# A change to a kernel

A Trainium2 kernel in Tile. Each change is traced through the code before it is run; then its result is given, and at the end why.

## The inputs

From the reference program:

~~~python
D_MODEL = 2048
BATCH = 1
SEQ = 256
DEPTH = 2
N_A_LAYERS = DEPTH // 2
N_B_LAYERS = DEPTH - N_A_LAYERS
BLK = 128
ROPE_THETA = 500000.0
NORM_EPS = 1e-6
A_HEAD_DIM = 128
A_HEADS = D_MODEL // A_HEAD_DIM
A_ROT_DIM = A_HEAD_DIM // 4
A_GROUPS = ((128, 1), (512, 4), (2048, 16))
N_A_GROUPS = len(A_GROUPS)
A_GROUP_WIDTH = A_HEADS * A_HEAD_DIM
B_HEADS = D_MODEL // 128
B_NOPE_DIM = 128
B_ROPE_DIM = 64
B_V_DIM = 128
B_Q_LORA = 512
B_KV_LORA = 512
FFN_HIDDEN = -(-(8 * D_MODEL) // (3 * 256)) * 256
kernel_name = 'yoco_dilated_mla_hybrid'
_drawn_inputs = setup_inputs
def setup_inputs(seed: int = 0) -> dict:
    key = jax.random.key(seed)
    ks = jax.random.split(key, 16)
    def w(k, shape, fan_in):
        return jax.random.normal(k, shape, jnp.float32) * fan_in ** -0.5
    def gain(k, shape):
        return 1.0 + 0.02 * jax.random.normal(k, shape, jnp.float32)
    a_cols = N_A_GROUPS * 3 * A_GROUP_WIDTH
    return {
        'x': jax.random.normal(ks[0], (BATCH, SEQ, D_MODEL), jnp.float32),
        'attn_norm_g': gain(ks[1], (DEPTH, D_MODEL)),
        'ffn_norm_g': gain(ks[2], (DEPTH, D_MODEL)),
        'a_w_qkv': w(ks[3], (N_A_LAYERS, D_MODEL, a_cols), D_MODEL),
        'a_w_o': w(ks[4], (N_A_LAYERS, A_GROUP_WIDTH, D_MODEL), A_GROUP_WIDTH),
        'kv_norm_g': gain(ks[5], (D_MODEL,)),
        'b_w_kv_a': w(ks[6], (D_MODEL, B_KV_LORA + B_ROPE_DIM), D_MODEL),
        'b_kv_a_norm_g': gain(ks[7], (B_KV_LORA,)),
        'b_w_kv_b': w(ks[8], (B_KV_LORA, B_HEADS * (B_NOPE_DIM + B_V_DIM)), B_KV_LORA),
        'b_w_q_a': w(ks[9], (N_B_LAYERS, D_MODEL, B_Q_LORA), D_MODEL),
        'b_q_a_norm_g': gain(ks[10], (N_B_LAYERS, B_Q_LORA)),
        'b_w_q_b': w(ks[11], (N_B_LAYERS, B_Q_LORA, B_HEADS * (B_NOPE_DIM + B_ROPE_DIM)), B_Q_LORA),
        'b_w_o': w(ks[12], (N_B_LAYERS, B_HEADS * B_V_DIM, D_MODEL), B_HEADS * B_V_DIM),
        'ffn_w_gu': w(ks[13], (DEPTH, D_MODEL, 2 * FFN_HIDDEN), D_MODEL),
        'ffn_w_down': w(ks[14], (DEPTH, FFN_HIDDEN, D_MODEL), FFN_HIDDEN),
        'final_norm_g': gain(ks[15], (D_MODEL,)),
    }
def setup_inputs(seed=0):
    import zlib
    import numpy as np
    out = dict(_drawn_inputs(seed))
    spreads = {}
    factors = {'attn_norm_g': 6.712,
     'ffn_norm_g': 2.72,
     'kv_norm_g': 8.0,
     'b_kv_a_norm_g': 8.0,
     'b_q_a_norm_g': 8.0,
     'final_norm_g': 2.747}
    for name, (base, spread) in spreads.items():
        noise = np.random.default_rng([zlib.crc32(name.encode()), seed]).standard_normal(out[name].shape)
        drawn = base * np.exp(spread * noise) if base else spread * noise
        out[name] = __import__('jax').numpy.asarray(drawn.astype(out[name].dtype))
    for name, factor in factors.items():
        out[name] = (out[name] * factor).astype(out[name].dtype)
    return out
~~~

## The kernel

This version passes the check below.

~~~python
import math
from contextlib import ExitStack
import numpy as np
import concourse.bass as bass
import concourse.tile as tile
from concourse import mybir
from concourse._compat import with_exitstack
F32 = mybir.dt.float32
F32R = mybir.dt.float32r
I32 = mybir.dt.int32
AF = mybir.ActivationFunctionType
ALU = mybir.AluOpType
AX = mybir.AxisListType
P = 128
S = 256
NT = S // P
D = 2048
KD = D // P
HEADS = 16
A_GROUPS = ((128, 1), (512, 4), (2048, 16))
NG = len(A_GROUPS)
A_ROT = 32
THETA = 500000.0
EPS = 1e-6
LORA = 512
KL = LORA // P
ROPE = 64
NOPE = 128
QH = NOPE + ROPE
FF = 5632
KF = FF // P
NEG = -1e30
LAG_S, LAG_V = 2, 3
WARM = 10
FFN_PARTS = ((0, 16), (16, 16), (32, 12))
C_ID, C_MB, C_CB, C_SB = 0, 128, 512, 768
C_M0, C_M1, C_M2, C_CA, C_SA, C_END = 1024, 1536, 1792, 2048, 2304, 2560
SEVEN = (2, 4, 6)
SEVEN_A = (3, 6)
def shape_constants():
    c = np.zeros((P, C_END), np.float32)
    c[:, C_ID:C_ID + P] = np.eye(P, dtype=np.float32)
    def allowed(q, k, window, dil):
        dist = q - k
        return (dist >= 0) & (dist <= window) & (dist % dil == 0)
    def put(at, blocks):
        m = np.concatenate([allowed(q[:, None], k[None, :], w, d) for q, k, w, d in blocks], axis=1)
        c[:, at:at + m.shape[1]] = np.where(m, np.float32(0.0), np.float32(NEG))
    i = np.arange(P)
    par = (2 * i, 2 * i + 1)
    order = np.concatenate(par)
    put(C_M0, [(q, order, *A_GROUPS[0]) for q in par])
    put(C_M1, [(q, q, *A_GROUPS[1]) for q in par])
    put(C_M2, [(q, q, *A_GROUPS[2]) for q in par])
    put(C_MB, [(i, i, S, 1), (i + P, np.arange(S), S, 1)])
    def angles(dim):
        f = np.float32(THETA) ** (-np.arange(0, dim, 2, dtype=np.float32) / np.float32(dim))
        a = np.arange(S, dtype=np.float32)[:, None] * f.astype(np.float32)[None, :]
        return np.cos(a).T.astype(np.float32), np.sin(a).T.astype(np.float32)
    ca, sa = (t[:, order] for t in angles(A_ROT))
    c[:A_ROT, C_CA:C_CA + S] = np.concatenate([ca, ca], axis=0)
    c[:A_ROT, C_SA:C_SA + S] = np.concatenate([-sa, sa], axis=0)
    cb, sb = angles(ROPE)
    c[:, C_CB:C_CB + S] = np.concatenate([cb, cb, cb, cb], axis=0)
    c[:, C_SB:C_SB + S] = np.concatenate([-sb, sb, -sb, sb], axis=0)
    return c
class WeightStream:
    def __init__(self, nc, raw_pool, hl_pool, units, raw_bufs, ahead):
        self.nc, self.raw_pool, self.hl_pool, self.units = nc, raw_pool, hl_pool, units
        self.raw_bufs, self.ahead = raw_bufs, ahead
        self.raws, self.parts, self.sum_tiles = {}, {}, None
        self.n_raw = self.n_split = self.at = 0
    def load(self, upto):
        while self.n_raw < min(upto, len(self.units)):
            ap, _, form = self.units[self.n_raw]
            t = self.raw_pool.tile([P, 2048], F32, tag="raw", name="raw", bufs=self.raw_bufs)
            if form in ("eight", "seven"):
                v = t.rearrange("p (k n c) -> p k n c", n=2, c=512)
                for n in range(2):
                    self.nc.sync.dma_start(out=v[:, :, 1 - n, :], in_=ap[n])
                self.raws[self.n_raw] = t
                self.n_raw += 1
                continue
            _, nk, ncol = ap.shape
            v = t[:, :nk * ncol].rearrange("p (k c) -> p k c", c=ncol)
            self.nc.sync.dma_start(out=v, in_=ap)
            self.raws[self.n_raw] = v
            self.n_raw += 1
    def pieces(self, raw, hi, lo, form, gain):
        _, nk, ncol = raw.shape
        if form == "heads":
            for a, b, at in ((0, NOPE, 0), (NOPE, QH, 2 * NOPE)):
                src = raw.rearrange("p k (h e) -> p k h e", h=2)[:, :, :, a:b]
                dst = [t[:, :, at:at + 2 * (b - a)].rearrange("p k (h e) -> p k h e", h=2) for t in (hi, lo)]
                for hh in range(2):
                    yield src[:, :, hh, :], dst[0][:, :, hh, :], dst[1][:, :, hh, :], None
        elif gain is None:
            flat = lambda t: t.rearrange("p k c -> p (k c)")
            n = nk // 2
            for ks in (slice(0, n), slice(n, nk)):
                yield flat(raw[:, ks]), flat(hi[:, ks]), flat(lo[:, ks]), None
        else:
            for k in range(nk):
                src, dst = raw[:, k, :], [hi[:, k, :], lo[:, k, :]]
                if form == "dup":
                    src = src.unsqueeze(1).broadcast_to([P, 2, ncol])
                    dst = [t.rearrange("p (o c) -> p o c", o=2) for t in dst]
                yield src, dst[0], dst[1], gain[:, k:k + 1]
    def split(self, upto):
        nc = self.nc
        while self.n_split < min(upto, len(self.units)):
            self.load(self.n_split + 1)
            raw = self.raws.pop(self.n_split)
            _, gain, form = self.units[self.n_split]
            if form in ("eight", "seven"):
                self.parts[self.n_split] = self.split_blocks(raw, form)
                self.n_split += 1
                continue
            _, nk, ncol = raw.shape
            if form == "dup":
                ncol *= 2
            hi = self.hl_pool.tile([P, 2048], F32R, tag="hi", name="hi", bufs=self.ahead + 1)
            lo = self.hl_pool.tile([P, 2048], F32R, tag="lo", name="lo", bufs=self.ahead + 1)
            view = lambda t: t[:, :nk * ncol].rearrange("p (k c) -> p k c", c=ncol)
            hi, lo = view(hi), view(lo)
            for src, h, l, g in self.pieces(raw, hi, lo, form, gain):
                if g is None:
                    nc.scalar.copy(out=h, in_=src)
                    nc.vector.tensor_tensor(out=l, in0=src, in1=h.bitcast(F32), op=ALU.subtract)
                else:
                    nc.scalar.activation(out=h, in_=src, func=AF.Copy, scale=g)
                    nc.vector.scalar_tensor_tensor(out=l, in0=src, scalar=g, in1=h.bitcast(F32),
                                                   op0=ALU.mult, op1=ALU.subtract)
            self.parts[self.n_split] = (hi, lo)
            self.n_split += 1
    def halve(self, hi, lo, src):
        self.nc.scalar.copy(out=hi, in_=src)
        self.nc.vector.tensor_tensor(out=lo, in0=src, in1=hi.bitcast(F32), op=ALU.subtract)
    def split_blocks(self, raw, form):
        hi, lo = [self.hl_pool.tile([P, 2048], F32R, tag=n, name=n, bufs=self.ahead + 1) for n in ("hi", "lo")]
        blk = lambda t, i: t[:, i * 512:(i + 1) * 512]
        if form == "eight":
            for i in (slice(0, 1024), slice(1024, 2048)):
                self.halve(hi[:, i], lo[:, i], raw[:, i])
            return hi, lo
        i = slice(512, 2048)
        self.halve(hi[:, i], lo[:, i], raw[:, i])
        th, tl = self.sum_tiles()
        b12, b11, b22, b21 = [blk(raw, j) for j in range(4)]
        tt = self.nc.vector.tensor_tensor
        tt(out=b22, in0=b22, in1=b12, op=ALU.subtract)
        tt(out=b12, in0=b12, in1=b11, op=ALU.subtract)
        tt(out=b11, in0=b11, in1=b22, op=ALU.add)
        tt(out=b21, in0=b21, in1=b11, op=ALU.subtract)
        for i in (slice(0, 1024), slice(1024, 2048)):
            self.halve(th[:, i], tl[:, i], raw[:, i])
        return hi, lo, th, tl
    def remaining(self):
        return len(self.units) - self.at
    def next(self):
        self.split(self.at + self.ahead + 1)
        self.load(self.n_split + self.raw_bufs)
        got = self.parts.pop(self.at)
        self.at += 1
        return got
class Later:
    def __init__(self):
        self.now, self.items = 0, []
    def put(self, tiles, fn):
        self.items.append((self.now + tiles, fn))
    def tick(self):
        self.now += 1
        due = [fn for at, fn in self.items if at <= self.now]
        self.items = [i for i in self.items if i[0] > self.now]
        for fn in due:
            fn()
@with_exitstack
def kernel_body(ctx, tc, consts, x, attn_norm_g, ffn_norm_g, a_w_qkv, a_w_o, kv_norm_g,
                       b_w_kv_a, b_kv_a_norm_g, b_w_kv_b, b_w_q_a, b_q_a_norm_g, b_w_q_b, b_w_o,
                       ffn_w_gu, ffn_w_down, final_norm_g, out):
    nc = tc.nc
    mm = nc.tensor.matmul
    cpool = ctx.enter_context(tc.tile_pool(name="cpool", bufs=1))
    bigs = [ctx.enter_context(tc.tile_pool(name="big0", bufs=1))]
    rawp = ctx.enter_context(tc.tile_pool(name="rawp", bufs=3))
    hlp = ctx.enter_context(tc.tile_pool(name="hlp", bufs=3))
    small = ctx.enter_context(tc.tile_pool(name="small", bufs=2))
    tmp = ctx.enter_context(tc.tile_pool(name="tmp", bufs=2))
    ps_acc = ctx.enter_context(tc.tile_pool(name="ps_acc", bufs=2, space=bass.MemoryType.PSUM))
    ps_one = ctx.enter_context(tc.tile_pool(name="ps_one", bufs=4, space=bass.MemoryType.PSUM))
    def acc_tile():
        return ps_acc.tile([P, 2, 512], F32, tag="acc", name="acc")
    def bank():
        return ps_one.tile([P, 512], F32, tag="bank", name="bank")
    stage_a = ExitStack()
    a_pool = stage_a.enter_context(tc.tile_pool(name="stage_a", bufs=1))
    def big_tile(i, shape, dtype, name):
        return bigs[i].tile(shape, dtype, tag="big", name=name)
    ones = cpool.tile([P, P], F32, name="ones")
    nc.vector.memset(ones, 1.0)
    idle = bank()
    for _ in range(WARM):
        mm(out=idle[:, :P], lhsT=ones, rhs=ones, start=True, stop=True)
    ident = cpool.tile([P, P], F32, name="ident")
    nc.sync.dma_start(out=ident, in_=consts[:, C_ID:C_ID + P])
    def gain_cols(vec, name):
        n = vec.shape[0] // P
        row = tmp.tile([P, 2, S], F32, tag="t1", name=name + "_row")[:n, 0, :P]
        nc.scalar.dma_start(out=row, in_=vec.rearrange("(k p) -> k p", p=P))
        cols = cpool.tile([P, n], F32, name=name)
        def turn():
            ps = bank()
            nc.tensor.transpose(out=ps[:, :n], in_=row, identity=ident[:n, :n])
            nc.vector.tensor_copy(out=cols, in_=ps[:, :n])
        return cols, turn
    g_attn, turn_attn = gain_cols(attn_norm_g.rearrange("l d -> (l d)"), "g_attn")
    g_attn0, g_attn1 = g_attn[:, :KD], g_attn[:, KD:]
    rest = [ffn_norm_g.rearrange("l d -> (l d)"), kv_norm_g, b_kv_a_norm_g, b_q_a_norm_g[0]]
    n_rest = [v.shape[0] // P for v in rest]
    g_rest = cpool.tile([P, sum(n_rest)], F32, name="g_rest")
    cuts = [sum(n_rest[:i]) for i in range(len(rest) + 1)]
    g_ffn, g_kv, g_c, g_q = [g_rest[:, a:b] for a, b in zip(cuts, cuts[1:])]
    def load_rest():
        nc.sync.dma_start(out=cst_a[0], in_=consts[:, C_M0:])
        nc.sync.dma_start(out=cst, in_=consts[:, C_MB:C_M0])
        row = cpool.tile([sum(n_rest), P], F32, name="g_row")
        for v, a, b in zip(rest, cuts, cuts[1:]):
            nc.sync.dma_start(out=row[a:b, :], in_=v.rearrange("(k p) -> k p", p=P))
        def turn():
            n = sum(n_rest)
            ps = bank()
            nc.tensor.transpose(out=ps[:, :n], in_=row, identity=ident[:n, :n])
            nc.vector.tensor_copy(out=g_rest, in_=ps[:, :n])
        later.put(4, turn)
    units = []
    def add_unit(w, k0, nk, c0, ncol, gain=None, form=None):
        v = w.rearrange("(k p) c -> p k c", p=P)
        units.append((v[:, k0:k0 + nk, c0:c0 + ncol], None if gain is None else gain[:, k0:k0 + nk], form))
    wq = a_w_qkv[0]
    def qkv_col(g, which, head):
        return ((g * 3 + which) * HEADS + head) * P
    def paired(w, kp, at):
        v = w.rearrange("(k p) c -> p k c", p=P)
        return [v[:, 2 * kp:2 * kp + 2, b:b + 512] for b in at]
    for quad in range(HEADS // 4):
        if quad > 0:
            at = [qkv_col(g, 2, quad * 4) for g in range(2)]
            for kp in range(KD // 2):
                units.append((paired(wq, kp, at), None, "seven" if kp in SEVEN_A else "eight"))
        for g in range(NG) if quad == 0 else (2,):
            k = 0
            for nk in (2, 2, 4, 4, 4) if quad == g == 0 else (4, 4, 4, 4):
                add_unit(wq, k, nk, qkv_col(g, 2, quad * 4), 512)
                k += nk
        for pair in range(2):
            for g in range(NG):
                for which in range(2):
                    for k in range(0, KD, 8):
                        add_unit(wq, k, 8, qkv_col(g, which, quad * 4 + pair * 2), 256)
    def units_o(w):
        for c in range(0, D, 512):
            for k in range(0, HEADS, 4):
                add_unit(w, k, 4, c, 512)
    def units_ffn(layer):
        for k0, n in FFN_PARTS:
            for j in range(k0, k0 + n, 4):
                for kp in range(KD // 2):
                    units.append((paired(ffn_w_gu[layer], kp, (j * P, FF + j * P)), None,
                                  "seven" if j > 0 and kp in SEVEN else "eight"))
            for c in range(0, D, 512):
                for k in range(k0, k0 + n, 4):
                    add_unit(ffn_w_down[layer], k, 4, c, 512)
    units_o(a_w_o[0])
    units_ffn(0)
    for k in range(0, KD, 4):
        add_unit(b_w_q_a[0], k, 4, 0, 512, g_attn1)
    for k in range(0, KD, 4):
        add_unit(b_w_kv_a, k, 4, 0, 512, g_kv)
    for k in range(0, KD, 8):
        add_unit(b_w_kv_a, k, 8, LORA, ROPE, g_kv, form="dup")
    for hp in range(HEADS // 2):
        add_unit(b_w_kv_b, 0, KL, hp * 512, 512)
        add_unit(b_w_q_b[0], 0, KL, hp * 2 * QH, 2 * QH, form="heads")
    units_o(b_w_o[0])
    units_ffn(1)
    ws = WeightStream(nc, rawp, hlp, units, raw_bufs=3, ahead=2)
    later = Later()
    xt = a_pool.tile([P, NT, D], F32, name="xt")
    oT_f = xt.rearrange("p t (h s) -> p (t h) s", s=S)
    sums_a = [a_pool.tile([P, 2048], F32R, name=n) for n in ("th_a", "tl_a")]
    ws.sum_tiles = lambda: sums_a
    xv = x[0].rearrange("(p t) d -> p t d", t=NT)
    X_CHUNKS = ((0, 256), (256, 256), (512, 512), (1024, 512), (1536, 512))
    for i, (c0, w) in enumerate(X_CHUNKS):
        nc.sync.dma_start(out=xt[:, :, c0:c0 + w], in_=xv[:, :, c0:c0 + w])
        ws.load(i + 1)
    cst, cst_a = cpool.tile([P, C_M0 - C_MB], F32, name="cst"), []
    later.put(3, load_rest)
    def con(at, n, rows=P):
        t, base = (cst, C_MB) if at < C_M0 else (cst_a[0], C_M0)
        return t[:rows, at - base:at - base + n]
    cos_b, sin_b = con(C_CB, S), con(C_SB, S)
    mhalf = cpool.tile([P, NT], F32, name="mhalf")
    nc.vector.memset(mhalf, -0.5)
    def put_split(dst_hi, dst_lo, src, scale=None):
        if scale is None:
            nc.scalar.copy(out=dst_hi, in_=src)
            nc.vector.tensor_tensor(out=dst_lo, in0=src, in1=dst_hi.bitcast(F32), op=ALU.subtract)
        else:
            nc.scalar.activation(out=dst_hi, in_=src, func=AF.Copy, scale=scale)
            nc.vector.scalar_tensor_tensor(out=dst_lo, in0=src, scalar=scale, in1=dst_hi.bitcast(F32),
                                           op0=ALU.mult, op1=ALU.subtract)
    def squares(src, total, on_vector=False):
        n = src.shape[-1]
        junk = tmp.tile([P, 2, S], F32, tag="t1", name="junk")
        junk = junk.rearrange("p a b -> p (a b)")[:, :n]
        if on_vector:
            nc.vector.tensor_tensor_reduce(out=junk, in0=src, in1=src, scale=1.0, scalar=0.0,
                                           op0=ALU.mult, op1=ALU.add, accum_out=total)
        else:
            nc.scalar.activation(out=junk, in_=src, func=AF.Square, accum_out=total)
    def transposed(srcs, dstT, k0, gain):
        n = srcs[0].shape[-1] // P
        for j in range(0, n, 2):
            ps = bank()
            for jj in range(2):
                for t in range(NT):
                    nc.tensor.transpose(out=ps[:, jj * S + t * P:jj * S + (t + 1) * P],
                                        in_=srcs[t][:, (j + jj) * P:(j + jj + 1) * P], identity=ident)
            if gain is None:
                pv = ps.rearrange("p (k t) -> p k t", t=S)
                ks = slice(k0 + j, k0 + j + 2)
                put_split(dstT[:, ks, 0:S], dstT[:, ks, S:2 * S], pv)
            else:
                for jj in range(2):
                    k = k0 + j + jj
                    put_split(dstT[:, k, 0:S], dstT[:, k, S:2 * S], ps[:, jj * S:(jj + 1) * S], gain[:, k:k + 1])
    def rsqrt_mean(ssq, n, dst):
        v = small.tile([P, NT], F32, name="rsq_v", tag="rsq_v")[:, :ssq.shape[-1]]
        nc.vector.tensor_scalar(out=v, in0=ssq, scalar1=1.0 / n, scalar2=EPS, op0=ALU.mult, op1=ALU.add)
        nc.gpsimd.tensor_tensor(out=dst, in0=v, in1=mhalf[:, :ssq.shape[-1]], op=ALU.pow)
    def token_scale(ssq, name):
        s = small.tile([P, NT], F32, name="ssum", tag="ssum")
        nc.vector.reduce_sum(out=s, in_=ssq, axis=AX.X)
        r = small.tile([P, NT], F32, name=name, tag=name, bufs=2)
        rsqrt_mean(s, D, r)
        return r
    def across(r, name):
        dg = tmp.tile([P, S], F32, tag="diag", name="diag", bufs=1)
        for t in range(NT):
            nc.vector.tensor_scalar(out=dg[:, t * P:(t + 1) * P], in0=ident, scalar1=r[:, t:t + 1],
                                    scalar2=None, op0=ALU.mult)
        ps = bank()
        mm(out=ps[:, :S], lhsT=ones, rhs=dg, start=True, stop=True)
        R = small.tile([P, S], F32, name=name, tag=name, bufs=1)
        nc.vector.tensor_copy(out=R, in_=ps[:, :S])
        return R
    def times_row(dst, R, n):
        nc.vector.tensor_tensor(out=dst, in0=dst, in1=R.unsqueeze(1).broadcast_to([P, n, S]), op=ALU.mult)
    def w_stationary(acc, hi, lo, xT, k0, first, last, cols):
        nk = hi.shape[1]
        for i, sl in enumerate(cols):
            for kk in range(nk):
                mm(out=acc[:, i, :], lhsT=sl(hi, kk), rhs=xT[:, k0 + kk, :], start=first and kk == 0, stop=False)
        for i, sl in enumerate(cols):
            for kk in range(nk):
                mm(out=acc[:, i, 0:S], lhsT=sl(lo, kk), rhs=xT[:, k0 + kk, 0:S], start=False,
                   stop=last and kk == nk - 1)
    def col(i, n=P):
        return lambda t, kk: t[:, kk, i * n:(i + 1) * n]
    def x_stationary(acc, hi, lo, xT, k0, first, last, rhs=None, ncol=512, ts=range(NT)):
        rhs = rhs or (lambda t, kk: t[:, kk, :])
        nk = hi.shape[1]
        for kk in range(nk):
            k = k0 + kk
            for t in ts:
                st, sp = first and kk == 0, last and kk == nk - 1
                xh = xT[:, k, t * P:(t + 1) * P]
                xl = xT[:, k, S + t * P:S + (t + 1) * P]
                mm(out=acc[:, t, :ncol], lhsT=xh, rhs=rhs(hi, kk), start=st, stop=False)
                mm(out=acc[:, t, :ncol], lhsT=xh, rhs=rhs(lo, kk), start=False, stop=False)
                mm(out=acc[:, t, :ncol], lhsT=xl, rhs=rhs(hi, kk), start=False, stop=sp)
    def product(stationary, xT, K, **kw):
        acc = acc_tile()
        k = 0
        while k < K:
            hi, lo = ws.next()
            nk = hi.shape[1]
            stationary(acc, hi, lo, xT, k, k == 0, k + nk == K, **kw)
            later.tick()
            k += nk
        return acc
    def power_of_two(rstd):
        r2, rem = [small.tile([P, NT], F32, tag=m, name=m) for m in ("r2", "rem")]
        nc.vector.tensor_scalar(out=r2.bitcast(I32), in0=rstd.bitcast(I32), scalar1=0x7F800000,
                                scalar2=None, op0=ALU.bitwise_and)
        nc.vector.tensor_scalar(out=rem.bitcast(I32), in0=rstd.bitcast(I32), scalar1=0x007FFFFF,
                                scalar2=0x3F800000, op0=ALU.bitwise_and, op1=ALU.bitwise_or)
        return r2, rem
    def scaled(xT, kp, R):
        x2 = xT[:, 2 * kp:2 * kp + 2, :].rearrange("p k (h s) -> p k h s", s=S)
        by = R.unsqueeze(1).unsqueeze(1).broadcast_to([P, 2, 2, S])
        nc.vector.tensor_tensor(out=x2, in0=x2.bitcast(F32), in1=by, op=ALU.mult)
    def sums(xT, kp, d):
        x2 = xT[:, 2 * kp:2 * kp + 2, :].bitcast(F32)
        f = tmp.tile([P, 2, S], F32, tag="t1", name="f")
        nc.vector.tensor_tensor(out=f, in0=x2[:, :, 0:S], in1=x2[:, :, S:2 * S], op=ALU.add)
        (a11, a21), (a12, a22) = [[f[:, k, t * P:(t + 1) * P] for t in range(NT)] for k in range(2)]
        g = tmp.tile([P, 4, P], F32, tag="t1", name="g")
        for i, x_, y_, op in ((0, a21, a22, ALU.add), (1, g[:, 0], a11, ALU.subtract),
                              (2, a11, a21, ALU.subtract), (3, a12, g[:, 1], ALU.subtract)):
            nc.vector.tensor_tensor(out=g[:, i], in0=x_, in1=y_, op=op)
        put_split(d[:, 0], d[:, 1], g)
    def mixed(xT, seven, forms, left, right, u2_tile):
        la, ra = acc_tile(), acc_tile()
        pb = None
        def mul(out, x, w, i, st, sp):
            (xh, xl), (wh, wl) = x, [t[:, i * 512:(i + 1) * 512] for t in w]
            mm(out=out, lhsT=xh, rhs=wh, start=st, stop=False)
            mm(out=out, lhsT=xh, rhs=wl, start=False, stop=False)
            mm(out=out, lhsT=xl, rhs=wh, start=False, stop=sp)
        for kp in range(KD // 2):
            w = ws.next()
            x = lambda t, kk: [xT[:, 2 * kp + kk, o + t * P:o + (t + 1) * P] for o in (0, S)]
            if kp in seven:
                i = seven.index(kp)
                st, sp = i == 0, i == len(seven) - 1
                if st:
                    pb = [bank() for _ in range(4)]
                y = lambda j: [forms[:, i, h, j, :] for h in range(2)]
                mul(pb[0], x(0, 0), w[:2], 1, st, sp)
                mul(la[:, 0], x(0, 1), w[:2], 3, False, False)
                mul(ra[:, 0], y(3), w[:2], 2, False, False)
                mul(la[:, 1], x(1, 1), w[2:], 3, False, False)
                mul(pb[1], y(0), w[2:], 0, st, sp)
                mul(pb[2], y(1), w[2:], 1, st, sp)
                mul(pb[3], y(2), w[2:], 2, st, sp)
            else:
                st, sp = kp == 0, kp == KD // 2 - 1
                for acc, n in ((la, 1), (ra, 0)):
                    for t in range(NT):
                        mul(acc[:, t], x(t, 0), w, n, st, False)
                        mul(acc[:, t], x(t, 1), w, n + 2, False, sp)
            later.tick()
            if seven and kp == seven[-1]:
                u2 = u2_tile()
                nc.scalar.copy(out=left[:, 0], in_=pb[0])
                for o, x_, y_ in ((u2, pb[2], left[:, 0]), (left[:, 1], pb[3], u2),
                                  (right[:, 0], pb[1], u2), (right[:, 1], pb[1], left[:, 1])):
                    nc.vector.tensor_tensor(out=o, in0=x_, in1=y_, op=ALU.add)
        if not seven:
            return la, ra
        for acc, d in ((la, left), (ra, right)):
            nc.vector.tensor_tensor(out=d, in0=acc, in1=d, op=ALU.add)
        return left, right
    def halves(acc, n, dst):
        t1 = tmp.tile([P, 2, S], F32, tag="t1", name="t1")
        nc.scalar.copy(out=t1[:, :n, :], in_=acc[:, :n, S:2 * S])
        nc.vector.tensor_tensor(out=dst, in0=acc[:, :n, 0:S], in1=t1[:, :n, :], op=ALU.add)
    def masked(dst, ps, mk, mx):
        nc.vector.tensor_tensor_reduce(out=dst, in0=ps, in1=mk, scale=1.0, scalar=-3e38,
                                       op0=ALU.add, op1=ALU.max, accum_out=mx)
    def softmax(parts, m, scale, nscale):
        nb = small.tile([P, NT], F32, tag="sm_nb", name="sm_nb")
        if isinstance(scale, float):
            nc.vector.tensor_scalar(out=nb, in0=m, scalar1=nscale, scalar2=None, op0=ALU.mult)
            by = lambda t: scale
        else:
            nc.vector.tensor_tensor(out=nb, in0=m, in1=nscale, op=ALU.mult)
            by = lambda t: scale[:, t:t + 1]
        rs = small.tile([P, NT], F32, tag="sm_rs", name="sm_rs")
        ri = small.tile([P, NT], F32, tag="sm_ri", name="sm_ri")
        for t in range(NT):
            nc.scalar.activation(out=parts[t], in_=parts[t], func=AF.Exp, bias=nb[:, t:t + 1],
                                 scale=by(t), accum_out=rs[:, t:t + 1])
        nc.vector.reciprocal(out=ri, in_=rs)
        for t in range(NT):
            nc.vector.tensor_scalar(out=parts[t], in0=parts[t], scalar1=ri[:, t:t + 1],
                                    scalar2=None, op0=ALU.mult)
    def keys_first(blocks, pool):
        ps = bank()
        n = len(blocks) * P
        for i, b in enumerate(blocks):
            nc.tensor.transpose(out=ps[:, i * P:(i + 1) * P], in_=b, identity=ident)
        pt = pool.tile([P, 512], F32, tag="pt", name="pt", bufs=2)
        nc.any.tensor_copy(out=pt[:, :n], in_=ps[:, :n])
        return pt
    ssq_x = small.tile([P, NT, len(X_CHUNKS)], F32, name="ssq_x", tag="ssq_x", bufs=1)
    xT = big_tile(0, [P, KD, 2 * S], F32R, "xT_a")
    turn_attn()
    for i, (c0, w) in enumerate(X_CHUNKS):
        src = [xt[:, t, c0:c0 + w] for t in range(NT)]
        transposed(src, xT, c0 // P, g_attn0)
    for i, (c0, w) in enumerate(X_CHUNKS):
        for t in range(NT):
            squares(xt[:, t, c0:c0 + w], ssq_x[:, t, i:i + 1], on_vector=i < 2)
    rstd = token_scale(ssq_x, "rstd")
    r2_a, rem_a = power_of_two(rstd)
    row_a = {}
    later.put(6, lambda: row_a.update(R=across(r2_a, "R")))
    sc = small.tile([P, NT], F32, name="sc", tag="sc", bufs=1)
    nc.vector.tensor_scalar(out=sc, in0=rem_a, scalar1=P ** -0.5, scalar2=None, op0=ALU.mult)
    nsc = small.tile([P, NT], F32, name="nsc", tag="nsc", bufs=1)
    nc.vector.tensor_scalar(out=nsc, in0=rem_a, scalar1=-(P ** -0.5), scalar2=None, op0=ALU.mult)
    swap = [(i + 16) % 32 for i in range(32)]
    with tc.tile_pool(name="attn_a", bufs=2) as ap:
        cst_a.append(ap.tile([P, C_END - C_M0], F32, name="cst_a", bufs=1))
        cos_a, sin_a = con(C_CA, S, A_ROT), con(C_SA, S, A_ROT)
        forms_a = ap.tile([P, len(SEVEN_A), 2, 4, P], F32R, name="forms_a", bufs=1)
        for kp in range(KD // 2):
            later.put(7 + kp // 2, lambda kp=kp: scaled(xT, kp, row_a["R"]))
        later.put(11, lambda: row_a.update(R=across(rem_a, "R")))
        for i, kp in enumerate(SEVEN_A):
            later.put(12 + i, lambda i=i, kp=kp: sums(xT, kp, forms_a[:, i]))
        def rope_a(t):
            sw = ap.tile([A_ROT, 2, S], F32, tag="sw", name="sw", bufs=1)
            nc.vector.stream_shuffle(sw, t[:A_ROT], swap)
            bc = lambda r: r.unsqueeze(1).broadcast_to([A_ROT, 2, S])
            nc.vector.tensor_tensor(out=sw, in0=sw, in1=bc(sin_a), op=ALU.mult)
            nc.vector.tensor_tensor(out=t[:A_ROT], in0=t[:A_ROT], in1=bc(cos_a), op=ALU.mult)
            nc.vector.tensor_tensor(out=t[:A_ROT], in0=t[:A_ROT], in1=sw, op=ALU.add)
        def scores_a(g, q, kt, st):
            if g == 0:
                st["sm"] = [ap.tile([P, NT, 512], F32, tag="sm", name="sm", bufs=3) for _ in range(2)]
                st["mx"] = [small.tile([P, NT, NG], F32, tag="mx", name="mx", bufs=4) for _ in range(2)]
            for hh in range(2):
                ps = bank()
                for t in range(NT):
                    qt = slice(t * P, (t + 1) * P)
                    ks, n, o, mk = ((slice(0, S), S, 0, C_M0), (qt, P, S, C_M1), (qt, P, S + P, C_M2))[g]
                    mm(out=ps[:, t * n:(t + 1) * n], lhsT=q[:, hh, qt], rhs=kt[:, hh, ks], start=True, stop=True)
                    masked(st["sm"][hh][:, t, o:o + n], ps[:, t * n:(t + 1) * n], con(mk + t * n, n),
                           st["mx"][hh][:, t, g:g + 1])
            if g == NG - 1:
                for hh in range(2):
                    m = small.tile([P, NT], F32, tag="sm_m", name="sm_m")
                    nc.vector.reduce_max(out=m, in_=st["mx"][hh], axis=AX.X)
                    softmax([st["sm"][hh][:, t, :] for t in range(NT)], m, sc, nsc)
        def values_a(head, sm, vs):
            hs = slice(head % 4 * P, (head % 4 + 1) * P)
            p0 = keys_first([sm[:, t, a * P:(a + 1) * P] for a in range(NT) for t in range(NT)], ap)
            p12 = keys_first([sm[:, t, o:o + P] for o in (S, S + P) for t in range(NT)], ap)
            ot = bank()
            for a in range(NT):
                mm(out=ot[:, :S], lhsT=vs[0][:, a, hs], rhs=p0[:, a * S:(a + 1) * S], start=a == 0, stop=False)
            for g in (1, 2):
                for t in range(NT):
                    o = (g - 1) * S + t * P
                    mm(out=ot[:, t * P:(t + 1) * P], lhsT=vs[g][:, t, hs], rhs=p12[:, o:o + P], start=False,
                       stop=(g, t) == (2, NT - 1))
            back = lambda d: d.rearrange("p (i t) -> p t i", t=NT)
            src = ot[:, :S].rearrange("p (t i) -> p t i", t=NT)
            if head < HEADS - 2:
                nc.scalar.copy(out=back(oT_f[:, head, :]), in_=src)
            else:
                put_split(back(oT[:, head, 0:S]), back(oT[:, head, S:2 * S]), src)
        def output_parts(h0, h1):
            put_split(oT[:, h0:h1, 0:S], oT[:, h0:h1, S:2 * S], oT_f[:, h0:h1, :])
        for quad in range(HEADS // 4):
            vs = [ap.tile([P, NT, 512], F32, tag=f"v{g}", name=f"v{g}", bufs=1) for g in range(NG)]
            def put_v(v, acc, by):
                for t in range(NT):
                    nc.scalar.activation(out=v[:, t, :], in_=acc[:, t, :], func=AF.Copy, scale=by[:, t:t + 1])
            if quad > 0:
                mixed(xT, SEVEN_A, forms_a, vs[0], vs[1],
                      lambda: tmp.tile([P, 2, S], F32, tag="t1", name="u2").rearrange("p a b -> p (a b)"))
                for v in vs[:2]:
                    put_v(v, v, rem_a)
            for g in range(NG) if quad == 0 else (2,):
                put_v(vs[g], product(x_stationary, xT, KD), rem_a if quad > 0 or g == 2 else rstd)
            for pair in range(2):
                st = {}
                for g in range(NG):
                    qk = []
                    for which in range(2):
                        if (quad, pair, g, which) == (HEADS // 4 - 1, 1, NG - 1, 1):
                            oT = xT
                            for h0 in (0, 4):
                                later.put(1, lambda h0=h0: output_parts(h0, h0 + 4))
                            for h0, h1 in ((8, 12), (12, HEADS - 2)):
                                later.put(2, lambda h0=h0, h1=h1: output_parts(h0, h1))
                        acc = product(w_stationary, xT, KD, cols=(col(0), col(1)))
                        t = ap.tile([P, 2, S], F32, tag=f"qk{which}", name=f"qk{which}")
                        halves(acc, 2, t)
                        if which == 1:
                            times_row(t, row_a["R"], 2)
                        rope_a(t)
                        qk.append(t)
                    later.put(LAG_S, lambda g=g, qk=qk, st=st: scores_a(g, *qk, st))
                for hh in range(2):
                    later.put(LAG_V, lambda head=quad * 4 + pair * 2 + hh, hh=hh, st=st, vs=vs:
                              values_a(head, st["sm"][hh], vs))
        acc_o = product(x_stationary, oT, HEADS)
        assert not later.items
    stage_a.close()
    bigs.append(ctx.enter_context(tc.tile_pool(name="big1", bufs=1)))
    hpool = ctx.enter_context(tc.tile_pool(name="hpool", bufs=1))
    h = hpool.tile([P, NT, D], F32, name="h")
    nc.sync.dma_start(out=h, in_=x[0].rearrange("(t p) d -> p t d", p=P))
    def chunk(t, c):
        return h[:, t, c * 512:(c + 1) * 512]
    def out_projection(acc, oT, gain, name, buf):
        xT = big_tile(buf, [P, KD, 2 * S], F32R, name)
        ssq = small.tile([P, NT, 4], F32, name="ssq_o", tag="ssq4")
        for c in range(4):
            if c > 0:
                acc = product(x_stationary, oT, HEADS)
            cs = slice(c * 512, (c + 1) * 512)
            nc.vector.tensor_tensor(out=h[:, :, cs], in0=acc, in1=h[:, :, cs], op=ALU.add)
            for t in range(NT):
                squares(chunk(t, c), ssq[:, t, c:c + 1])
            later.put(1, lambda c=c: transposed([chunk(t, c) for t in range(NT)], xT, 4 * c, gain))
        return xT, token_scale(ssq, "rstd")
    def ffn(xT, rstd, finish, buf):
        with tc.tile_pool(name="ffn", bufs=1) as fp:
            ws.sum_tiles = lambda: [fp.tile([P, 2048], F32R, tag=n, name=n) for n in ("th", "tl")]
            r2, rem = power_of_two(rstd)
            row = {}
            later.put(1, lambda: row.update(R=across(r2, "R")))
            forms = fp.tile([P, len(SEVEN), 2, 4, P], F32R, name="forms")
            def prepared(kp):
                scaled(xT, kp, row["R"])
                if kp in SEVEN:
                    sums(xT, kp, forms[:, SEVEN.index(kp)])
            for part, (k0, n) in enumerate(FFN_PARTS):
                last = part == len(FFN_PARTS) - 1
                hT = big_tile(buf, [P, 16, 2 * S], F32R, "hT")
                for j in range(0, n, 4):
                    gate, up = [fp.tile([P, NT, 512], F32, tag=m, name=m) for m in ("gate", "up")]
                    first = k0 + j == 0
                    if first:
                        for kp in range(KD // 2):
                            later.put(kp + 3, lambda kp=kp: prepared(kp))
                    g, u = mixed(xT, () if first else SEVEN, forms, gate, up,
                                 lambda: fp.tile([P, 512], F32, tag="u2", name="u2"))
                    sc_ = rstd if first else rem
                    for t in range(NT):
                        nc.scalar.activation(out=gate[:, t], in_=g[:, t], func=AF.Silu, scale=sc_[:, t:t + 1])
                    for t in range(NT):
                        nc.vector.scalar_tensor_tensor(out=up[:, t], in0=u[:, t], scalar=sc_[:, t:t + 1],
                                                       in1=gate[:, t], op0=ALU.mult, op1=ALU.mult)
                    later.put(1, lambda j=j, up=up, hT=hT:
                              transposed([up[:, t, :] for t in range(NT)], hT, j, None))
                def add(acc, c, t):
                    nc.vector.tensor_tensor(out=chunk(t, c), in0=acc[:, t, :], in1=chunk(t, c), op=ALU.add)
                    if last:
                        finish(c, t)
                for c in range(4):
                    if ws.remaining() > n // 4:
                        acc = product(x_stationary, hT, n)
                        for t in range(NT):
                            add(acc, c, t)
                    else:
                        accs = [acc_tile() for _ in range(NT)]
                        tiles = [ws.next() for _ in range(n // 4)]
                        for t in range(NT):
                            for i, (hi, lo) in enumerate(tiles):
                                x_stationary(accs[t], hi, lo, hT, 4 * i, i == 0, i == len(tiles) - 1, ts=(t,))
                            add(accs[t], c, t)
    xT, rstd = out_projection(acc_o, oT, g_ffn[:, :KD], "xT_f0", 1)
    nxt = {}
    def finish0(c, t):
        if (c, t) == (0, 0):
            nxt["xT"] = big_tile(1, [P, KD, 2 * S], F32R, "xT_b")
            nxt["ssq"] = small.tile([P, NT, 4], F32, name="ssq_b", tag="ssq4")
        squares(chunk(t, c), nxt["ssq"][:, t, c:c + 1])
        if t == NT - 1:
            later.put(1, lambda: transposed([chunk(u, c) for u in range(NT)], nxt["xT"], 4 * c, None))
    ffn(xT, rstd, finish0, 0)
    xT = nxt["xT"]
    rstd = token_scale(nxt["ssq"], "rstd")
    row = {}
    later.put(1, lambda: row.update(R=across(rstd, "R")))
    ccT = big_tile(0, [P, 2 * KL, 2 * S], F32R, "ccT")
    rstd2 = small.tile([P, NT], F32, name="rstd2", tag="rstd2", bufs=1)
    nc.vector.tensor_tensor(out=rstd2, in0=rstd, in1=rstd, op=ALU.mult)
    with tc.tile_pool(name="attn_b", bufs=2) as bp:
        def rope_b(dst, t):
            sw = bp.tile([P, S], F32, tag="swb", name="swb", bufs=1)
            for a, b in ((0, 32), (32, 0), (64, 96), (96, 64)):
                nc.vector.tensor_copy(out=sw[a:a + 32, :], in_=t[b:b + 32, :])
            nc.vector.tensor_tensor(out=sw, in0=sw, in1=sin_b, op=ALU.mult)
            nc.vector.tensor_tensor(out=t, in0=t, in1=cos_b, op=ALU.mult)
            for d, rows in dst:
                nc.vector.tensor_tensor(out=d[rows], in0=t[rows], in1=sw[rows], op=ALU.add)
        def latent(at, gain, lag):
            acc = product(x_stationary, xT, KD)
            s2 = small.tile([P, NT], F32, name="ssq_c", tag="ssq_c")
            for t in range(NT):
                squares(acc[:, t, :], s2[:, t:t + 1])
            nc.vector.tensor_tensor(out=s2, in0=s2, in1=rstd2, op=ALU.mult)
            f = small.tile([P, NT], F32, name="f_c", tag="f_c")
            rsqrt_mean(s2, LORA, f)
            nc.vector.tensor_tensor(out=f, in0=f, in1=rstd, op=ALU.mult)
            cc = []
            for t in range(NT):
                c = bp.tile([P, 2, S], F32, tag="vb", name="cc").rearrange("p a b -> p (a b)")
                nc.scalar.activation(out=c, in_=acc[:, t, :], func=AF.Copy, scale=f[:, t:t + 1])
                cc.append(c)
            later.put(lag, lambda: transposed(cc, ccT[:, at:at + KL, :], 0, gain))
        latent(KL, g_q, 1)
        latent(0, g_c, 1)
        acc = product(w_stationary, xT, KD, cols=(col(0),))
        kpe_raw = bp.tile([P, S], F32, tag="pe", name="kpe_raw")
        halves(acc, 1, kpe_raw.unsqueeze(1))
        times_row(kpe_raw.unsqueeze(1), row["R"], 1)
        kpe = bp.tile([P, S], F32, tag="kpe", name="kpe", bufs=1)
        rope_b(((kpe, slice(0, P)),), kpe_raw)
        scale = QH ** -0.5
        qz = [[bp.tile([P, S], F32, tag=f"qz{b}{hh}", name=f"qz{b}{hh}", bufs=1) for hh in range(2)]
              for b in range(2)]
        for b in range(2):
            nc.vector.memset(qz[b][0][ROPE:, :], 0.0)
            nc.vector.memset(qz[b][1][:ROPE, :], 0.0)
        def scores_b(q, z, kn, st):
            for hh in range(2):
                ps = bank()
                sm = bp.tile([P, 384], F32, tag="smb", name="smb", bufs=3)
                mx = small.tile([P, NT], F32, tag="mxb", name="mxb", bufs=4)
                parts = []
                for t, (a, b) in enumerate(((0, P), (P, 384))):
                    qs, ks = slice(t * P, (t + 1) * P), slice(0, b - a)
                    mm(out=ps[:, a:b], lhsT=q[:, hh, qs], rhs=kn[:, hh, ks], start=True, stop=False)
                    mm(out=ps[:, a:b], lhsT=z[hh][:, qs], rhs=kpe[:, ks], start=False, stop=True)
                    masked(sm[:, a:b], ps[:, a:b], con(C_MB + a, b - a), mx[:, t:t + 1])
                    parts.append(sm[:, a:b])
                softmax(parts, mx, scale, -scale)
                st.append(sm)
        def values_b(head, sm, v):
            hs = slice(head % 2 * P, (head % 2 + 1) * P)
            pt = keys_first([sm[:, a:a + P] for a in (0, P, 2 * P)], bp)
            ot = bank()
            mm(out=ot[:, :S], lhsT=v[:, 0, hs], rhs=pt[:, :S], start=True, stop=False)
            mm(out=ot[:, P:S], lhsT=v[:, 1, hs], rhs=pt[:, S:384], start=False, stop=True)
            put_split(oT[:, head, 0:S], oT[:, head, S:2 * S], ot[:, :S])
        oT = None
        for hp in range(HEADS // 2):
            hi, lo = ws.next()
            acc = acc_tile()
            w_stationary(acc, hi, lo, ccT, 0, True, True, (col(0), col(2)))
            acc_v = acc_tile()
            x_stationary(acc_v, hi, lo, ccT, 0, True, True, ncol=S,
                         rhs=lambda t, kk: t[:, kk, :].rearrange("p (h e) -> p h e", h=2)[:, :, P:])
            later.tick()
            kn = bp.tile([P, 2, S], F32, tag="kn", name="kn")
            halves(acc, 2, kn)
            v = bp.tile([P, NT, S], F32, tag="vb", name="vb")
            nc.scalar.copy(out=v, in_=acc_v[:, :, :S])
            hi, lo = ws.next()
            acc = acc_tile()
            w_stationary(acc, hi, lo, ccT[:, KL:, :], 0, True, True, (col(0), col(1)))
            acc_p = acc_tile()
            w_stationary(acc_p, hi, lo, ccT[:, KL:, :], 0, True, True, (col(2),))
            later.tick()
            if oT is None:
                oT = big_tile(1, [P, HEADS, 2 * S], F32R, "oT_b")
            q = bp.tile([P, 2, S], F32, tag="qn", name="qn")
            halves(acc, 2, q)
            qpe = bp.tile([P, S], F32, tag="pe", name="qpe")
            halves(acc_p, 1, qpe.unsqueeze(1))
            z = qz[hp % 2]
            rope_b(((z[0], slice(0, ROPE)), (z[1], slice(ROPE, P))), qpe)
            st = []
            later.put(1, lambda q=q, z=z, kn=kn, st=st: scores_b(q, z, kn, st))
            for hh in range(2):
                later.put(2, lambda head=hp * 2 + hh, hh=hh, st=st, v=v: values_b(head, st[hh], v))
        acc_o = product(x_stationary, oT, HEADS)
        assert not later.items
    xT, rstd = out_projection(acc_o, oT, g_ffn[:, KD:], "xT_f1", 0)
    ssq_f = small.tile([P, NT, 4], F32, name="ssq_f", tag="ssq4")
    ov = out[0].rearrange("(t p) d -> p t d", p=P)
    fin = {}
    def finish1(c, t):
        if (c, t) == (0, 0):
            fin["g"] = big_tile(0, [P, D], F32, "gfin")
            nc.sync.dma_start(out=fin["g"], in_=final_norm_g.unsqueeze(0).broadcast_to([P, D]))
        squares(chunk(t, c), ssq_f[:, t, c:c + 1])
        g = [fin["g"][:, i * 512:(i + 1) * 512] for i in range(4)]
        if c < 3:
            nc.vector.tensor_tensor(out=chunk(t, c), in0=chunk(t, c), in1=g[c], op=ALU.mult)
            return
        s = small.tile([P, 1], F32, name="ssum_f", tag="ssum_f")
        nc.vector.reduce_sum(out=s, in_=ssq_f[:, t, :], axis=AX.X)
        r = small.tile([P, 1], F32, name="rstd_f", tag="rstd_f")
        rsqrt_mean(s, D, r)
        for i in (0, 1, 2, 3):
            piece = chunk(t, i)
            if i == 3:
                nc.vector.scalar_tensor_tensor(out=piece, in0=piece, scalar=r, in1=g[i],
                                               op0=ALU.mult, op1=ALU.mult)
            elif i == 1:
                nc.scalar.activation(out=piece, in_=piece, func=AF.Copy, scale=r)
            else:
                nc.vector.tensor_scalar(out=piece, in0=piece, scalar1=r, scalar2=None, op0=ALU.mult)
            (nc.sync, nc.scalar)[i % 2].dma_start(out=ov[:, t, i * 512:(i + 1) * 512], in_=piece)
    ffn(xT, rstd, finish1, 1)
_INS = ['x', 'attn_norm_g', 'ffn_norm_g', 'a_w_qkv', 'a_w_o', 'kv_norm_g', 'b_w_kv_a', 'b_kv_a_norm_g',
        'b_w_kv_b', 'b_w_q_a', 'b_q_a_norm_g', 'b_w_q_b', 'b_w_o', 'ffn_w_gu', 'ffn_w_down', 'final_norm_g']
_OUTS = [((1, S, D), 'float32')]
def kernel(**inputs):
    import numpy as _np
    import concourse.bacc as _bacc
    import concourse.tile as _tile
    from concourse import mybir as _mybir
    from concourse.bass_utils import run_bass_kernel_spmd as _run
    nc = _bacc.Bacc("TRN2", target_bir_lowering=False, num_devices=1)
    arrays, args = {}, []
    every = {"consts": shape_constants(), **{n: inputs[n] for n in _INS}}
    for name, value in every.items():
        a = _np.ascontiguousarray(value)
        arrays[f"in_{name}_dram"] = a
        args.append(nc.dram_tensor(f"in_{name}_dram", a.shape, _mybir.dt.from_np(a.dtype), kind="ExternalInput").ap())
    for i, (shape, dtype) in enumerate(_OUTS):
        dt = _mybir.dt.from_np(_np.dtype(dtype))
        args.append(nc.dram_tensor(f"out_{i}_dram", shape, dt, kind="ExternalOutput").ap())
    with _tile.TileContext(nc) as tc:
        kernel_body(tc, *args)
    r = _run(nc, [arrays], core_ids=[0])
    got = tuple(r.results[0][f"out_{i}_dram"] for i in range(len(_OUTS)))
    return got[0]
~~~

## The check

Each version is built for the chip and then run in the instruction-level simulator with its race detector on. The run must end, and the outputs must be finite and agree with the reference within bounds. A version can fail by a data race, a semaphore race, a deadlock, NaN or inf, wrong values, a read of memory that it has not written, or a refusal by the build. The simulator fills memory that was never written with NaN and refuses most reads of bytes that still belong to an earlier tile. Tile gives a tile its slot at its first write; tiles of one tag take their slots in the order in which the code first writes them, while other ready work may be reordered; a deadlock over slots is found when the kernel is built.

## Change 1, to the kernel above

~~~diff
--- before.py
+++ after.py
@@ -36,7 +36,7 @@
 C_ID, C_MB, C_CB, C_SB = 0, 128, 512, 768
 C_M0, C_M1, C_M2, C_CA, C_SA, C_END = 1024, 1536, 1792, 2048, 2304, 2560
 SEVEN = (2, 4, 6)
-SEVEN_A = (3, 6)
+SEVEN_A = (2, 4, 6)
 def shape_constants():
     c = np.zeros((P, C_END), np.float32)
     c[:, C_ID:C_ID + P] = np.eye(P, dtype=np.float32)
~~~

### Trace

1. The diff has one hunk. `SEVEN_A` goes from `(3, 6)` to `(2, 4, 6)`. Through it change the "seven" marks in `units` for quads 1 to 3, the shape of `forms_a` (tag `forms_a`), the `later.put(12 + i, ...)` calls, and, in `mixed`, the trip on which `pb` takes four PSUM tiles of tag `bank`.

2. Space, in bytes per partition. `forms_a` is 3·2·4·128·4 = 12288, up from 8192.
 - `cpool`: 512 + 512 + 128 + 224 + 512 + 3584 + 32 = 5504.
 - `big0` 32768; `rawp` 3·8192 = 24576; `hlp` 6·8192 = 49152; `tmp` 4096 + 1024 = 5120.
 - `small`: `R` 1024, `ssq_x` 64, and 39 slots of 32, together 2336.
 - `stage_a`: `xt` 16384 plus two sums 16384 = 32768.
 - `attn_a`: 6144 + 12288 + 2048 + 12288 (`sm`) + 12288 (`v0..v2`) + 8192 (`qk`) + 4096 (`pt`) = 57344.

 The total is 209568. The Trainium skill's SBUF page gives about 208 KiB usable, so about 3,300 remain and the larger tile fits.

3. Are the three forms written in time? `scaled` for kp 2, 4, 6 is put at ticks 8, 9, 10, and `sums` at 12, 13, 14. Quad 0 alone takes well over 50 ticks (13 value units and 24 query/key units give 37 before the wider accounting of lags; 37 suffices). The correction is simple: quad 0 has 37 ticks, and 14 lies inside them. Reads in `mixed` begin at quad 1. `seven.index(kp)` gives 0, 1, 2, within `forms`. Closed.

4. Do units and consumers agree? Both test the same tuple: `"seven" if kp in SEVEN_A` and `if kp in seven`. `split_blocks` leaves block 0 of `hi` and `lo` unwritten for "seven"; `mul` reads blocks 1, 3, 2 of `w[:2]` and all four of `w[2:]`. Trip kp 0 is "eight", so `la` and `ra` are started before any start-False matmul; kp 7 is "eight" and stops them. `pb` starts at i = 0 and stops at i = 2. The arithmetic stands.

5. Which deferred work falls inside the span that holds `pb`? Take quad 0 to quad 1. After the last product of pair 1 the counter is N. Then `later.put(LAG_S, ...)` places `scores_a` at N+2, and `later.put(LAG_V, ...)` places two `values_a` calls at N+3. `mixed` ticks once per trip, at its end:
 - kp 0: N+1, nothing from these.
 - kp 1: N+2, `scores_a` for g = 2.
 - kp 2: the matmuls come first, then N+3 runs both `values_a`.

 With first entry 3, kp 2 was an "eight" trip and `values_a` took its banks before `pb`. Now `st` is true at kp 2, so `pb = [bank() for _ in range(4)]` is made and all four tiles are written by `mul` before that tick.

6. Can `values_a` obtain a bank? Pool `ps_one` has `bufs=4` under tag `bank`, and the four `pb` tiles fill it. `keys_first` does `ps = bank()` and its transpose is the fifth first write, behind `pb` in the tag's order. It must wait for a `pb` tile to be released. The readers of `pb` are issued only after kp 6: `nc.scalar.copy(out=left[:, 0], in_=pb[0])`, then sums of `pb[2]`, `pb[3]`, `pb[1]`, which go through `left[:, 0]` and `u2`.

7. Could the kp 4 and kp 6 matmuls be moved ahead of the stalled transposes so that these readers run? Their weights and `forms_a` do not depend on `values_a`, so that reordering is open and is no blockage by itself.

8. Can the copy into `left[:, 0]` run, then? `left` is the new `vs[0]`, tag `v0`, `bufs=1`, made for quad 1. Its first write is this copy. The slot still belongs to quad 0's `vs[0]`, whose last readers are in `values_a`: `mm(out=ot[:, :S], lhsT=vs[0][:, a, hs], rhs=p0...)`. Those need `p0`, which comes from the transpose waiting for a bank. The ring is: bank for `keys_first` waits on release of `pb`; `pb[0]` waits on the copy; the copy waits on slot `v0`; slot `v0` waits on `values_a`; `values_a` waits on the bank. `pb[1..3]` release only through sums that follow `left[:, 0]`, so no other bank frees.

9. Does the same tuple in `ffn` show otherwise? There `left` is `gate`, and the pending `transposed` call has lag 1, so it draws its banks at kp 0, before `pb` at kp 2. It does not touch the ring of step 8.

10. Weighing: space, forms, indices and arithmetic close. The slot cycle at quad 1, kp 2, follows from the tag orders alone and holds on every schedule, and it is found while the kernel is built. The forecast is a deadlock over slots of `bank` and `v0`.

Verdict before the run: it deadlocks (chance of passing: 4 in 100).

### Result

The version deadlocked.

~~~text
DeadlockException: Deadlock detected!
Tile bank_2077 (needed by I-2078, InstMatmult from kernel.py::484) is waiting for a slot of tag 'bank' (without tag= or offset=, a tile's tag is its name) of pool 'ps_one' (bufs=4); all of that tag's slots are held by bank_2052, bank_2053, bank_2054, bank_2055.
Tile v0_1928 (needed by I-2250, InstTensorCopy from kernel.py::447) is waiting for a slot of tag 'v0' (without tag= or offset=, a tile's tag is its name) of pool 'attn_a' (bufs=1); all of that tag's slots are held by v0_238.
Tile acc_2293 (needed by I-2302, InstMatmult from kernel.py::380) is waiting for a slot of tag 'acc' (without tag= or offset=, a tile's tag is its name) of pool 'ps_acc' (bufs=2); all of that tag's slots are held by acc_1931, acc_1932.
Tile hi_2326 (needed by I-2328, InstTensorCopy from kernel.py::128) is waiting for a slot of tag 'hi' (without tag= or offset=, a tile's tag is its name) of pool 'hlp' (bufs=3); all of that tag's slots are held by hi_2220, hi_2255, hi_2294.
Tile raw_2332 (needed by I-2333, InstDMACopy from kernel.py::86) is waiting for a slot of tag 'raw' (without tag= or offset=, a tile's tag is its name) of pool 'rawp' (bufs=3); all of that tag's slots are held by raw_2226, raw_2261, raw_2300.
If the tiles on a line above must be live at the same time, raise bufs= for their tag or give some of them another tag.
  line 816, in kernel: with _tile.TileContext(nc) as tc:
~~~

## Trying a fix

Step 8 found this ring: `bank_2077` waits behind `bank_2052` to `bank_2055` in `keys_first`, and `v0_1928` waits for `v0_238`. `values_a` must draw banks before kp 2, so `LAG_V` becomes 2. Separately, two-trip spacing overwrites the permanent `sums_a` while still needed; rotating tiles cure that.

~~~diff
--- before.py
+++ after.py
@@ -31,5 +31,5 @@
 KF = FF // P
 NEG = -1e30
-LAG_S, LAG_V = 2, 3
+LAG_S, LAG_V = 2, 2
 WARM = 10
 FFN_PARTS = ((0, 16), (16, 16), (32, 12))
@@ -288,6 +288,5 @@
     xt = a_pool.tile([P, NT, D], F32, name="xt")
     oT_f = xt.rearrange("p t (h s) -> p (t h) s", s=S)
-    sums_a = [a_pool.tile([P, 2048], F32R, name=n) for n in ("th_a", "tl_a")]
-    ws.sum_tiles = lambda: sums_a
+    ws.sum_tiles = lambda: [a_pool.tile([P, 2048], F32R, tag=n, name=n) for n in ("th_a", "tl_a")]
     xv = x[0].rearrange("(p t) d -> p t d", t=NT)
     X_CHUNKS = ((0, 256), (256, 256), (512, 512), (1024, 512), (1536, 512))
~~~

`scores_a` and then `values_a` now run at N+2, after kp 1 and before `pb`. `ws.next()` at kp 2 prepares kp 4, and at kp 4 it prepares kp 6; fresh sum tiles keep the earlier values until their matmuls finish. Two tags with one slot each still take 16384 bytes. The last heads are written before `acc_o` reads them. The remaining risks are another slot ring and the error bound with three block products. Chance of passing: 88 in 100.

The patched version passed the check.

The run confirms that the two hunks together pass the check; the patched version was not run on a chip. It tested neither hunk alone, so the overwrite of `sums_a` rests on the code. The patch cures the ring and keeps all three entries of `SEVEN_A`. It gives up the tick between the last group's `scores_a` and `values_a`, for every head pair of stage A.

## Why change 1 failed

The rule that decides the case is that a tile whose tag has no free slot waits for a release, and here the release waits through `v0` on the call that needs the slot. The message shows which tags are full; the release order comes from the code. Before the change, first entry 3 protected these lines: `values_a` took its banks at the end of kp 2.

The code shows a second fault, hidden by the first. With `ahead=2`, `ws.next()` splits the unit two trips on before the current trip's matmuls are issued. A permanent tile written there again holds the later unit's halves when the earlier unit's matmuls read it, and Tile keeps that program order. Entries 3 and 6 lie three trips apart, so kp 6 was split at kp 4, after the matmuls of kp 3. With entries 2, 4 and 6 the earlier halves must be kept until their matmuls have read them, and a fresh tile for each split does that.

On a chip. The build stops while the instructions are being ordered, so no program exists and nothing reaches a chip.

The trace in hindsight. The forecast was right, and by the real cause of the deadlock. Step 8 decided it, on top of the tick count in step 5 and the fifth bank in step 6.

Step 3 is false where it says "well over 50 ticks": quad 0 has 13 value units and 24 query/key units, 37 ticks, which the same step then puts right. Its closing holds, since the last `sums` is due at tick 14.

Step 4 is false where it ends "The arithmetic stands", and so is step 10 where it says that the arithmetic closes. Step 4 checked which blocks are read, not when `th_a` and `tl_a` are written again. With entries two trips apart, kp 2 and kp 4 would read the sums of kp 4 and kp 6. The build stopped before any value was computed, so this rests on the code; the patched version mends it.

The result settles step 7: whatever reordering was open, the copy I-2250 still waited for the `v0` slot, so it freed no bank. Step 9 looked at `ffn` for the ring alone; the fresh tiles that `ffn` makes for its sums are what stage A lacked.

To carry over. When a change moves the trip on which a loop takes every slot of a tag, list the deferred calls due from that trip until the slots are released, and check whether releasing those slots waits, directly or through another tag that has no free slot, on a call that still needs one of them. When it also moves two such trips closer, compare their distance with how far ahead a permanent tile is written.
